# A change to a kernel

A Trainium2 kernel in raw Bass. Each change is traced through the code before it is run; then its result is given, and at the end why.

## The inputs

From the reference program:

~~~python
D_MODEL = 1024
BATCH = 1
SEQ = 256
DEPTH = 2
HEAD_DIM = 64
A_HEADS = 8
B_HEADS = 4
C_HEADS = 4
A_WIDTH = A_HEADS * HEAD_DIM
B_WIDTH = B_HEADS * HEAD_DIM
C_WIDTH = C_HEADS * HEAD_DIM
MIX_WIDTH = A_WIDTH + B_WIDTH + C_WIDTH
MOBA_BLOCK = 256
MOBA_TOPK = 3
MOBA_QCHUNK = 128
RET_CHUNK = 256
MLSTM_CHUNK = 128
PAD_MULT = 256
CONV_K = 4
RMS_EPS = 1e-6
HEAD_NORM_EPS = 1e-5
ROPE_BASE = 10000.0
SPLIT_SIZES = [A_WIDTH] * 4 + [B_WIDTH] * 4 + [C_WIDTH] * 5 + [C_HEADS, C_HEADS]
N_IN = sum(SPLIT_SIZES)
DEPTH_2 = 1
GRID_W = 64
D_MIX = D_MODEL
N_Q_HEADS = 8
N_KV_HEADS = 2
GQA_GROUP = N_Q_HEADS // N_KV_HEADS
ATTN_W = N_Q_HEADS * HEAD_DIM
KV_W = N_KV_HEADS * HEAD_DIM
LRU_W = D_MIX - ATTN_W
LRU_BLOCKS = 8
LRU_BW = LRU_W // LRU_BLOCKS
LRU_C = 8.0
CONV_W = 4
CONV_PAD_L = 2
ROPE_THETA = 10000.0
ROPE_HALF = HEAD_DIM // 2
Q_BLOCK = 128
N_EXPERTS = 32
TOP_K = 4
D_FF = D_MODEL
SWIGLU_ALPHA = 1.702
SWIGLU_LIMIT = 7.0
MOE_BLOCK = 256
NORM_EPS = 1e-5
def setup_inputs(seed=0):
    out = dict(first_inputs(seed))
    for name, value in second_inputs(seed + 1).items():
        if name != "x":
            out[name + "_2"] = value
    return out
def setup_inputs(seed=0):
    import zlib
    import numpy as np
    out = dict(_drawn_inputs(seed))
    spreads = {}
    factors = {'b_gate_2': 8.0, 'b_up_2': 24.172, 'b_down_2': 8.0}
    for name, (base, spread) in spreads.items():
        noise = np.random.default_rng([zlib.crc32(name.encode()), seed]).standard_normal(out[name].shape)
        drawn = base * np.exp(spread * noise) if base else spread * noise
        out[name] = __import__('jax').numpy.asarray(drawn.astype(out[name].dtype))
    for name, factor in factors.items():
        out[name] = (out[name] * factor).astype(out[name].dtype)
    return out
~~~

## The kernel

This version passes the check below. Parts that the changes do not touch are left out, as marked.

~~~python
from contextlib import ExitStack
import numpy as np
import concourse.bass as bass
from concourse import mybir
F32 = mybir.dt.float32
I32 = mybir.dt.int32
U32 = mybir.dt.uint32
ALU = mybir.AluOpType
ACT = mybir.ActivationFunctionType
AX = mybir.AxisListType.X
P = 128
D = 1024
S = 256
TC = S // P
KC = D // P
HD = 64
DEPTH = 2
A_HEADS, B_HEADS, C_HEADS = 8, 4, 4
# ... lines 19 to 21 left out
E = 32
TOPK = 4
T = 64
SLOTS = 6
SLOT = 4096
CAUSAL = 3 * P
LRU_C, SWIGLU_ALPHA, SWIGLU_LIMIT = 8.0, 1.702, 7.0
RMS_EPS, HEAD_EPS, NORM_EPS = 1e-6, 1e-5, 1e-5
SCALE = HD ** -0.5
IN_GROUPS = [(4096, 264), (3072, 512), (0, 512), (512, 512), (3584, 512),
# ... lines 32 to 34 left out
BLOCK2_TURNS = 6
EXPERT_LOADS = [("w_gate_2", 0), ("w_gate_2", 1), ("w_up_2", 0), ("w_up_2", 1), ("w_down_2", 0), ("w_down_2", 1)]
EXPERT_TURNS = len(EXPERT_LOADS)
TR_L, PJ_L, SC_L = 16, 18, 27
ARG_L, RES_L, POW_L = 8, 11, 3
# ... lines 40 to 46 stand in the diff
        {"norm1": 0, "conv_w": 8, "conv_b": 24, "ba": 28, "bi": 36, "lam": 44, "attn_g": 52, "lru_g": 56, "norm2": 60}.items()}
N_ROWS = DEPTH * N_ROWS1 + 68
N_PARAM_LOADS = 3 * DEPTH + 9 + 6
def shape_constants():
    f = np.float32
# ... lines 52 to 88 left out
    at, pos = {}, 0
    for k, v in t.items():
        at[k] = (pos, v.shape[1])
        pos += v.shape[1]
    return np.concatenate([v.astype(f) for v in t.values()], 1), at
def build(nc, ins, out):
    consts_at = ins["consts_at"]
    ctx = ExitStack()
    with ctx:
        def sb(name, shape, dt=F32):
            return ctx.enter_context(nc.sbuf_tensor(name, shape, dt))
        def sem(name):
            return ctx.enter_context(nc.semaphore(name))
        ring = sb("ring", [P, SLOTS + 2, SLOT])
# ... lines 103 to 107 left out
        const = sb("const", [P, ins["consts"].shape[1]])
# ... lines 109 to 111 left out
        ident, ones = K("ident"), K("ones")
        x = sb("x", [P, TC, D])
        xn = sb("xn", [P, TC, D])
# ... lines 115 to 123 left out
        roww = sb("roww", [P, D])
        qkw = sb("qkw", [P, 2, HD])
        brout = sb("brout", [P, E])
        small = sb("small", [P, 256])
# ... lines 128 to 131 left out
        mem4 = sb("mem4", [P, C_HEADS * CAUSAL])
        mem5 = sb("mem5", [P, 6 * CAUSAL])
# ... lines 134 to 138 left out
        eg = before(0, 1024, (4, S))
# ... lines 140 to 156 left out
        free_at = consts_at["swap"][0]
# ... lines 158 to 178 left out
        top_at = sb("top_at", [P, TC, 8], U32)
        n_more, n_before = sb("n_more", [P, E], I32), sb("n_before", [P, E], I32)
        at = [0]
        def piece(*shape):
            n = int(np.prod(shape))
            a = mem2[:, at[0]:at[0] + n]
# ... lines 185 to 208 stand in the diff
        w_in_slot = [sem(f"w_in_slot{i}") for i in range(SLOTS + 2)]
        w_used = sem("w_used")
        load_begun = sem("load_begun")
        x_ready = sem("x_ready")
        xn_ready = sem("xn_ready")
        xw_ready = sem("xw_ready")
        tr_ready, tr_used = sem("tr_ready"), sem("tr_used")
        pj_ready, pj_used = sem("pj_ready"), sem("pj_used")
        sc_ready, sc_used = sem("sc_ready"), sem("sc_used")
        out_ready = sem("out_ready")
        act_arg, act_res = sem("act_arg"), sem("act_res")
        pow_arg, pow_res = sem("pow_arg"), sem("pow_res")
        probs_ready = sem("probs_ready")
        qkC_ready, rotB_ready = sem("qkC_ready"), sem("rotB_ready")
# ... lines 223 to 237 stand in the diff
            def go(self, i):
                i.then_inc(self.s, 1)
                self.n += 1
            def wait(self):
                self.eng.wait_ge(self.s, self.base + self.n)
            def do(self, i):
                self.go(i)
                self.wait()
# ... lines 246 to 253 left out
        for name, key, pat in (("norm1_g_2", "norm1", "(c p) -> c p"), ("conv_w_2", "conv_w", "t (c p) -> (t c) p"),
# ... lines 255 to 258 left out
            src = ins[name][0].rearrange(pat, p=P)
# ... lines 260 to 267 left out
        slot_base = [DEPTH * n + 1 for n in in_loads]
        @block.sync
        def _(sp):
# ... lines 271 to 276 left out
            def load(slot, dst, src):
                sp.dma_start(dst, src).then_inc(w_in_slot[slot], 16)
# ... lines 279 to 281 left out
            def slot_free(turn, l):
                if turn >= SLOTS:
                    sp.wait_ge(pj_ready, l * PJ_L + (PJ_0 + 2 * (turn - SLOTS + 1)))
                elif turn in (3, 4):
                    sp.wait_ge(out_ready, l * OUT_L + (OUT_0 - 4 + turn))
                else:
                    sp.wait_ge(pj_ready, l * PJ_L + [1, 3, 5, 0, 0, 1][turn])
                sp.sem_inc(load_begun, 1)
            with sp.Fori(0, DEPTH) as l:
                w_in = ins["w_in"][bass.ds(l, 1)].rearrange("a k n -> (a k) n")
                w_out = ins["w_out"][bass.ds(l, 1)].rearrange("a k n -> (a k) n")
                for turn in range(LAYER_TURNS - 1):
                    slot_free(turn, l)
                    if turn < len(IN_GROUPS):
                        load_cols(turn % SLOTS, w_in, *IN_GROUPS[turn])
                    else:
                        load_cols(turn % SLOTS, w_out, 512 * (turn - len(IN_GROUPS)), 512)
            for turn in range(BLOCK2_TURNS):
                slot_free(turn, DEPTH)
                if turn < len(IN2_GROUPS):
# ... lines 302 to 339 stand in the diff
        def _(pool):
            def load(dst, src, s):
                pool.dma_start(dst, src).then_inc(s, 16)
            load(wr[:, :, :], ins["w_router_2"][0].rearrange("(k p) n -> p k n", p=P), wr_in)
            load(roww[:, :], ins["final_norm_w"].partition_broadcast(P), roww_in)
# ... lines 345 to 347 left out
            def power(n, count):
                pool.wait_ge(pow_arg, count)
                pool.tensor_tensor(small[:, 32:32 + n], small[:, 0:n], minus_half[:, 0:n], ALU.pow).then_inc(pow_res, 1)
# ... lines 351 to 359 left out
            pool.wait_ge(sc_ready, DEPTH * SC_L)
            pool.memset(lru_w[:, :, :], 0.0).then_inc(lru_w_zero, 1)
            power2(4)
            pool.wait_ge(x_ready, 2 * DEPTH + 4)
            load(roww[:, :], ins["norm2_g_2"][0].partition_broadcast(P), roww_in)
# ... lines 365 to 374 stand in the diff
            load(roww[:, :], ins["final_g_2"].partition_broadcast(P), roww_in)
            power2(2)
        @block.scalar
        def _(act):
            A = nc.scalar.activation
            for dst, src in param_loads[1::2]:
                act.dma_start(dst, src).then_inc(params_in, 16)
# ... lines 382 to 385 left out
            def squares(s, ready, src, unread, at=64):
                for c in range(TC):
                    act.wait_ge(s, ready + (c + 1))
                    i = A(unread[:, c, :], src[:, c, :], ACT.Square, accum_out=small[:, at + c:at + 1 + c])
                i.then_inc(act_res, 1)
            with act.Fori(0, DEPTH) as l:
# ... lines 392 to 394 left out
                def used(i):
                    i.then_inc(pj_used, 1)
# ... lines 397 to 490 left out
            for d in range(2):
                for g in range(2):
                    for h in range(2):
                        b = unit2(6 + 4 * d + 2 * g + h)
                        for j in range(2):
                            c = 2 * h + j
                            i = A(gate[d][g][:, c, :], b[:, S * j:S * (j + 1)], ACT.Tanh, scale=0.5,
                                  bias=half_b[:, 8 * g + 4 * d + c:8 * g + 4 * d + c + 1])
# ... lines 499 to 503 left out
            for pair in range(4):
# ... lines 505 to 513 left out
                for j in range(2):
                    for c in range(TC):
                        n = 2 * j + c
                        i = A(p2[:, 2 * (pair % 2) + j, S * c:S * (c + 1)], score_banks(pair)[j][:, S * c:S * (c + 1)], ACT.Exp,
                              scale=SCALE, bias=neg2[:, 4 * (pair % 2) + n:4 * (pair % 2) + n + 1],
                              accum_out=sum2[:, 4 * (pair % 2) + n:4 * (pair % 2) + n + 1])
                i.then_inc(act_res, 1)
            for dst, src in ((sqL, gate[0][0]), (sqA, ao)):
                arg2()
                A(dst[:, :, :], src[:, :, :], ACT.Square).then_inc(act_res, 1)
            squares(x_ready, 2 * DEPTH + 4, x, xn)
            arg2()
            for c in range(TC):
                i = A(expL[:, c, :], logits[:, c, :], ACT.Exp, bias=negL[:, c:c + 1])
            i.then_inc(act_res, 1)
            act.sem_inc(ex["y_out"], 1)
# ... lines 530 to 563 stand in the diff
            tp = nc.tensor.transpose
            def arrived(slot, n):
                pe.wait_ge(w_in_slot[slot], n * 16)
            def slot_cols(slot, n):
                return ring[:, slot, 0:KC * n].rearrange("p (k n) -> p k n", n=n)
# ... lines 569 to 578 left out
            def causal_scores(b, stationary, moving, r):
                mm(b[:, 0:S], stationary[r:r + HD, 0:P], moving[r:r + HD, :], start=True, stop=True)
                return mm(b[:, S:CAUSAL], stationary[r:r + HD, P:S], moving[r:r + HD, P:S], start=True, stop=True,
                          skip_group_check=True)
# ... lines 583 to 759 left out
            def tr2():
                pe.wait_ge(tr_used, tr_n[0] - 1)
                tr_n[0] += 1
                return TR[tr_n[0] % 2]
# ... lines 764 to 862 left out
            def lru_rows(n):
# ... lines 864 to 866 left out
                i.then_inc(out_ready, 1)
# ... lines 868 to 870 left out
            attn_rows((1, 3), False).then_inc(out_ready, 1)
            pe.wait_ge(act_res, DEPTH * RES_L + 14)
# ... lines 873 to 878 left out
            i.then_inc(tr_ready, 1)
            pe.wait_ge(tr_used, tr_n[0])
            lru_rows(2)
            lru_rows(3)
            def halves(f):
# ... lines 884 to 914 stand in the diff
            for c in range(TC):
                for k in range(KC):
# ... lines 917 to 1021 stand in the diff
            def bc(a, n):
                return a.unsqueeze(2).to_broadcast([a.shape[0], a.shape[1], n])
            v.wait_ge(x_in, 16)
            v.sem_inc(x_ready, 2)
            v.wait_ge(tr_ready, 1)
            v.tensor_copy(cols_all[:, 0:N_ROWS], TR[1][:, 0:N_ROWS]).then_inc(tr_used, 1)
            v.wait_ge(tr_used, 1)
            with v.Fori(0, DEPTH) as l:
# ... lines 1030 to 1032 left out
                def result(n):
                    v.wait_ge(act_res, l * RES_L + n)
                def tr(u):
                    v.wait_ge(tr_ready, l * TR_L + (u + 2))
# ... lines 1037 to 1044 left out
                def gated(out, tanh, z):
                    return stt(out=out, in0=tanh, scalar=1.0, in1=z, op0=ALU.add, op1=ALU.mult)
# ... lines 1047 to 1250 left out
            def result2():
                res.n += 1
                res.wait()
            def powered(i):
                i.then_inc(pow_arg, 1)
                n_pow[0] += 1
                v.wait_ge(pow_res, n_pow[0])
            def tr2():
                n_tr[0] += 1
                v.wait_ge(tr_ready, n_tr[0])
                return TR[n_tr[0] % 2]
            def tr2_done(i):
                i.then_inc(tr_used, 1)
            def rstd(eps):
                powered(ts(small[:, 0:2], small[:, 64:66], 1.0 / D, eps, ALU.mult, ALU.add))
# ... lines 1266 to 1461 left out
            def select(at0, at1, ready):
                st2.go(ts(sel[:, 0, :], iota[:, 0:T], at0, None, ALU.is_equal))
                ts(sel[:, 1, :], iota[:, 0:T], at1, None, ALU.is_equal).then_inc(ready, 1)
# ... lines 1465 to 1486 left out
            for k in range(TOPK):
                for c in range(TC):
                    at = top_atf[:, c, k:k + 1]
# ... lines 1490 to 1494 left out
                if k < TOPK - 1:
                    st.wait()
            result2()
            v.wait_ge(mask_ready, 1)
            st.do(tt(gates, expL, mask, ALU.mult))
            st.do(v.tensor_reduce(rsum, gates, AX, ALU.add))
            st.do(v.reciprocal(rsum, rsum))
            tt(gates, gates, bc(rsum, E), ALU.mult).then_inc(gates_ready, 1)
# ... lines 1503 to 1617 stand in the diff
        'w_gate_2', 'b_gate_2', 'w_up_2', 'b_up_2', 'w_down_2', 'b_down_2', 'final_g_2']
def kernel(**inputs):
    import concourse.bacc as _bacc
    from concourse.bass_utils import run_bass_kernel_spmd as _run
    nc = _bacc.Bacc("TRN2", target_bir_lowering=False, num_devices=1)
    arrays, args = {}, {}
    tables, where = shape_constants()
# ... lines 1625 to 1633 left out
~~~

## The check

Each version is built for the chip and then run in the instruction-level simulator with its race detector on. The run must end, and the outputs must be finite and agree with the reference within bounds. A version can fail by a data race, a semaphore race, a deadlock, NaN or inf, wrong values, a read of memory that it has not written, or a refusal by the build. The simulator fills memory that was never written with NaN and refuses most reads of bytes that still belong to an earlier tile.

## Change 1, to the kernel above

~~~diff
--- before.py
+++ after.py
@@ -40,7 +40,10 @@
 OUT_L = 4
 PJ_0, OUT_0 = 5, 2
 STEPS_L = 105
-MAIN_STEPS, PRE_STEPS, EX_STEPS = 6, 1, 8
+BLOCK_STEPS = 4
+RING = SLOTS + 2
+RING_EXPERTS = 4
+MAX_BLOCKS = 48
 N_ROWS1 = 28
 COL1 = {"norm": 0, "conv_w": 8, "conv_b": 24}
 COL2 = {k: DEPTH * N_ROWS1 + v for k, v in
@@ -185,24 +188,29 @@
             at[0] += n
             return a if len(shape) == 1 else a.rearrange("p (c n) -> p c n", c=shape[0])
         logits, mask, expL, gates, half_gates = (piece(TC, E) for _ in range(5))
-        top, top_atf, place = piece(TC, 8), piece(TC, 8), piece(TC, E + 1)
-        negL, rsum, rest = piece(TC), piece(TC), piece(TC)
+        top, top_atf, place = piece(TC, 8), piece(TC, 8), piece(TC, E)
+        negL, rsum = piece(TC), piece(TC)
         nblk, ncum = piece(E), piece(E)
+        slot_at, slot_gate = piece(TC, MAX_BLOCKS), piece(TC, MAX_BLOCKS)
+        of_expert = piece(MAX_BLOCKS)[0:2 * E, :]
+        blocks_of, block_0, block_1, slot_0, mine = (piece(1)[0:2 * E, :] for _ in range(5))
+        totals = piece(E)
+        n_total = sb("n_total", [P, 1], I32)
         gatesT = mem4[0:E, D:D + S]
+        placeT = mem4[0:E, D + S:D + 2 * S]
         bdown = mem4[0:E, 0:D]
-        bias = const[:, free_at:free_at + 2 * D].rearrange("p (m n) -> p m n", m=2)
+        bias = const[0:2 * E, free_at:free_at + D]
         xs_sb, xT, g_sb, tanh_g = (mem1[:, 512 * i:512 * (i + 1)] for i in range(4))
         u_sb, h_sb, hT_sb, y_sb = (mem3[:, 512 * i:512 * (i + 1)] for i in range(4))
-        xTx, yx_sb = mem5[:, 0:512], mem5[:, 512:1024]
-        gT, gTx = mem5[:, 1024:1280], mem5[:, 1280:1536]
+        gT = mem5[:, 1024:1280]
         sel = mem5[:, 1536:1664].rearrange("p (c n) -> p c n", c=TC)
         selg = mem5[:, 1664:1920].rearrange("p (c n) -> p c n", c=TC)
-        bsel = mem5[:, 1920:1984]
+        bsel = mem5[0:2 * E, 1920:1984]
         bank = [ctx.enter_context(nc.psum_tensor(f"bank{i}", [P, 512], F32)) for i in range(8)]
         PJ, TR, SC = bank[0:4], bank[4:6], bank[6:8]
         LB = [bank[6], bank[7], bank[4], bank[5]]
-        DB = [bank[0], bank[2], bank[6], bank[7]]
-        GB, UB, YB, XS, XTB, HTB, OB = bank[0], bank[1], bank[2], bank[3], bank[4], bank[5], bank[6:8]
+        OUT = [bank[2], bank[3], bank[6], bank[7]]
+        GXS, UXT, YHT, GTB = bank[0], bank[1], bank[4], bank[5]
         x_in, consts_in = sem("x_in"), sem("consts_in")
         ident_in = sem("ident_in")
         params_in, roww_in = sem("params_in"), sem("roww_in")
@@ -223,15 +231,15 @@
         yC_ready, yB_ready = sem("yC_ready"), sem("yB_ready")
         fills = sem("fills")
         dve_step = sem("dve_step")
-        ex_step = sem("ex_step")
         xc_ready, lru_w_in, lru_w_zero = sem("xc_ready"), sem("lru_w_in"), sem("lru_w_zero")
         qk_ready, lru_ready, y2_ready = sem("qk_ready"), sem("lru_ready"), sem("y2_ready")
-        bias_zero, bias_in, bdown_in, wr_in = sem("bias_zero"), sem("bias_in"), sem("bdown_in"), sem("wr_in")
+        bias_in, bdown_in, wr_in = sem("bias_in"), sem("bdown_in"), sem("wr_in")
         mask_ready, gates_ready, count_ready = sem("mask_ready"), sem("gates_ready"), sem("count_ready")
+        tables_ready, first_ready = sem("tables_ready"), sem("first_ready")
         out_done = sem("out_done")
         ex = {n: sem("ex_" + n) for n in
-              ("sel", "xs", "xs_out", "xt", "xt_out", "gu", "gc", "eg", "h", "ht", "ht_out", "y", "y_out",
-               "selg", "gt", "gt_out", "o", "acc", "pe", "dve", "act", "bsel")}
+              ("sel", "xs", "xs_out", "xt", "xt_out", "g", "u", "gc", "eg", "h", "ht", "ht_out", "y", "y_out",
+               "selg", "gt", "gt_out", "bsel", "out")}
         class Steps:
             def __init__(self, eng, s, base=0):
                 self.eng, self.s, self.base, self.n = eng, s, base, 0
@@ -302,38 +310,34 @@
                     load_cols(turn, ins["w_in_2"][0], *IN2_GROUPS[turn])
                 else:
                     load_cols(turn, ins["w_out_2"][0], 512 * (turn - len(IN2_GROUPS)), 512)
-            def load_expert(e, free, odd):
-                for turn, (name, h) in enumerate(EXPERT_LOADS):
-                    free(turn)
-                    src = ins[name][0, e, 512 * h:512 * h + 512, :]
-                    slot = turn + (SLOTS if odd and turn < 2 else 0)
-                    load(slot, ring[:, slot, :], src.rearrange("a (p c) n -> p (a c n)", p=P))
-            def free_of_block2(turn):
-                if turn < 4:
-                    sp.wait_ge(pj_ready, PJ_0 + DEPTH * PJ_L + [2, 4, 6, 16][turn])
+            def load_turn(e, n):
+                name, h = EXPERT_LOADS[n % EXPERT_TURNS]
+                src = ins[name][0, e, 512 * h:512 * h + 512, :]
+                load(n % RING, ring[:, n % RING, :], src.rearrange("a (p c) n -> p (a c n)", p=P))
+            def free_before_experts(n):
+                if n < 4:
+                    sp.wait_ge(pj_ready, PJ_0 + DEPTH * PJ_L + [2, 4, 6, 16][n])
+                elif n < 6:
+                    sp.wait_ge(out_ready, OUT_0 + OUT_L * DEPTH + n)
+                elif n == 6:
+                    sp.wait_ge(x_ready, 2 * DEPTH + 6)
                 else:
-                    sp.wait_ge(out_ready, OUT_0 + OUT_L * DEPTH + turn)
-            def free_of_layers(turn):
-                if turn == 0:
-                    sp.wait_ge(x_ready, 2 * DEPTH + 6)
-                elif turn == 1:
                     sp.wait_ge(out_ready, OUT_0 + OUT_L * DEPTH + 6)
+            round_turns = RING_EXPERTS * EXPERT_TURNS
+            for n in range(round_turns):
+                if n < RING:
+                    free_before_experts(n)
                 else:
-                    sp.wait_ge(w_used, turn + 1)
-            def expert_free(e, turn):
-                if turn < 2:
-                    sp.wait_ge(w_used, (e - 2) * EXPERT_TURNS + (turn + 1))
-                else:
-                    sp.wait_ge(w_used, (e - 1) * EXPERT_TURNS + (turn + 1))
+                    sp.wait_ge(w_used, n - RING + 1)
                 sp.sem_inc(load_begun, 1)
-            load_expert(slice(0, 1), free_of_block2, 0)
-            load_expert(slice(1, 2), free_of_layers, 1)
-            with sp.Fori(0, E // 2 - 1) as pair:
-                for odd in range(2):
-                    e = pair * 2 + (2 + odd)
-                    load_expert(bass.ds(e, 1), lambda turn: expert_free(e, turn), odd)
-            for c in range(TC):
-                sp.wait_ge(x_ready, 2 * DEPTH + 9 + c)
+                load_turn(slice(n // EXPERT_TURNS, n // EXPERT_TURNS + 1), n)
+            with sp.Fori(0, E // RING_EXPERTS - 1) as turn:
+                for n in range(round_turns):
+                    sp.wait_ge(w_used, turn * round_turns + (round_turns + n - RING + 1))
+                    sp.sem_inc(load_begun, 1)
+                    load_turn(bass.ds(turn * RING_EXPERTS + (RING_EXPERTS + n // EXPERT_TURNS), 1), n)
+            for c in range(TC):
+                sp.wait_ge(x_ready, 2 * DEPTH + 7 + c)
                 sp.dma_start(out[0, P * c:P * (c + 1), :], xn[:, c, :]).then_inc(out_done, 16)
             sp.wait_ge(out_done, 16 * TC)
         @block.gpsimd
@@ -365,10 +369,8 @@
             power2(20)
             power2(4)
             pool.wait_ge(x_ready, 2 * DEPTH + 6)
-            pool.memset(bias[:, :, :], 0.0).then_inc(bias_zero, 1)
-            pool.wait_ge(bias_zero, 1)
-            load(bias[0:E, 0, :], ins["b_gate_2"][0], bias_in)
-            load(bias[0:E, 1, :], ins["b_up_2"][0], bias_in)
+            load(bias[0:E, :], ins["b_gate_2"][0], bias_in)
+            load(bias[E:2 * E, :], ins["b_up_2"][0], bias_in)
             load(bdown[:, :], ins["b_down_2"][0], bdown_in)
             power2(2)
             pool.wait_ge(xn_ready, DEPTH + 2)
@@ -530,34 +532,25 @@
             act.wait_ge(ex["xs"], 1)
             by_chunk = lambda a: a.rearrange("q (p c) -> q c p", c=4)
             as_chunks = lambda a: a.rearrange("q (c p) -> q c p", c=4)
-            A(as_chunks(xs_sb), by_chunk(XS[:, :]), ACT.Copy).then_inc(ex["xs_out"], 1)
-            act.wait_ge(count_ready, 2)
-            with act.Fori(0, E) as e:
-                first = act.value_load(n_before[0:1, bass.ds(e, 1)], min_val=0, max_val=16)
-                more = act.value_load(n_more[0:1, bass.ds(e, 1)], min_val=0, max_val=3)
-                with act.If(more > 0):
-                    with act.Fori(0, more) as b:
-                        j = first + b
-                        pe_at = lambda n: act.wait_ge(ex["pe"], j * 8 + n)
-                        dve_at = lambda n: act.wait_ge(ex["dve"], j * 7 + n)
-                        pe_at(1)
-                        A(as_chunks(xs_sb), by_chunk(XS[:, :]), ACT.Copy).then_inc(ex["act"], 1)
-                        dve_at(3)
-                        A(tanh_g, g_sb, ACT.Tanh, scale=SWIGLU_ALPHA / 2).then_inc(ex["act"], 1)
-                        pe_at(5)
-                        A(hT_sb, HTB[:, :], ACT.Copy).then_inc(ex["act"], 1)
-                        pe_at(6)
-                        A(yx_sb, YB[:, :], ACT.Copy).then_inc(ex["act"], 1)
-                act.wait_ge(ex["gc"], e + 1)
+            A(as_chunks(xs_sb), by_chunk(GXS[:, :]), ACT.Copy).then_inc(ex["xs_out"], 1)
+            act.wait_ge(count_ready, 3)
+            blocks = act.value_load(n_total[0:1, 0:1], min_val=E, max_val=MAX_BLOCKS - 1)
+            with act.Fori(0, blocks) as j:
+                act.wait_ge(ex["gc"], j + 1)
                 A(tanh_g, g_sb, ACT.Tanh, scale=SWIGLU_ALPHA / 2).then_inc(ex["eg"], 1)
-                act.wait_ge(ex["xs"], e + 2)
-                A(as_chunks(xs_sb), by_chunk(XS[:, :]), ACT.Copy).then_inc(ex["xs_out"], 1)
-                act.wait_ge(ex["ht"], e + 1)
-                A(hT_sb, HTB[:, :], ACT.Copy).then_inc(ex["ht_out"], 1)
-                act.wait_ge(w_used, e * EXPERT_TURNS + EXPERT_TURNS)
-                act.wait_ge(ex["o"], e * 2 + 2)
-                A(y_sb, YB[:, :], ACT.Copy).then_inc(ex["y_out"], 1)
-            squares(x_ready, 2 * DEPTH + 6, x, ring[:, 0, 0:2 * D].rearrange("p (c d) -> p c d", c=TC))
+                act.wait_ge(ex["xs"], j + 2)
+                A(as_chunks(xs_sb), by_chunk(GXS[:, :]), ACT.Copy).then_inc(ex["xs_out"], 1)
+                act.wait_ge(ex["ht"], j + 1)
+                A(hT_sb, YHT[:, :], ACT.Copy).then_inc(ex["ht_out"], 1)
+                act.wait_ge(ex["y"], j + 1)
+                A(y_sb, YHT[:, :], ACT.Copy).then_inc(ex["y_out"], 1)
+            unread = ring[:, 0, 0:2 * D].rearrange("p (n d) -> p n d", n=4)
+            for c in range(TC):
+                act.wait_ge(ex["out"], c + 1)
+                for h in range(2):
+                    n = 2 * c + h
+                    i = A(unread[:, n, :], OUT[n][:, :], ACT.Square, scale=D ** -0.5, accum_out=small[:, 64 + n:65 + n])
+            i.then_inc(act_res, 1)
         @block.tensor
         def _(pe):
             mm = nc.tensor.matmul
@@ -884,31 +877,36 @@
                 for n in range(2):
                     i = f(n, slice(T * n, T * (n + 1)))
                 return i
-            def gather(sel):
-                for c in range(TC):
-                    i = halves(lambda n, at: mm(XS[at, :], sel[:, c, :], xn[:, c, 512 * n:512 * (n + 1)],
-                                                start=(c == 0), stop=(c == TC - 1), skip_group_check=True))
+            def gather(begun=lambda i: None):
+                for c in range(TC):
+                    for n in range(2):
+                        i = mm(GXS[T * n:T * (n + 1), :], sel[:, c, :], xn[:, c, 512 * n:512 * (n + 1)], start=(c == 0),
+                               stop=(c == TC - 1), skip_group_check=True)
+                        if c == 0 and n == 0:
+                            begun(i)
                 return i
             def turn4(dst, src):
                 for c in range(4):
                     i = tp(dst[:, P * c:P * (c + 1)], src[:, P * c:P * (c + 1)], ident)
                 return i
-            def product(dst, slot, lhs, h, done, odd):
-                w = ring[:, slot + (SLOTS if odd and slot < 2 else 0), :].rearrange("p (c n) -> p c n", c=4)
+            def product(dst, slot, lhs, h, first, last, begun=lambda i: None):
+                w = ring[:, slot, :].rearrange("p (c n) -> p c n", c=4)
                 for c in range(4):
-                    i = halves(lambda n, at: mm(dst[at, :], lhs[:, c, T * h:T * (h + 1)], w[:, c, 512 * n:512 * (n + 1)],
-                                                start=(h == 0 and c == 0), stop=(done and h == 1 and c == 3),
-                                                skip_group_check=True))
+                    for n in range(2):
+                        i = mm(dst[T * n:T * (n + 1), :], lhs[:, c, T * h:T * (h + 1)], w[:, c, 512 * n:512 * (n + 1)],
+                               start=(first and c == 0), stop=(last and c == 3), skip_group_check=True)
+                        if c == 0 and n == 0:
+                            begun(i)
                 return i
-            def biases(m):
-                return halves(lambda n, at: mm((GB, UB)[m][at, :], bsel[:, :], bias[:, m, 512 * n:512 * (n + 1)],
-                                               start=False, stop=True, skip_group_check=True))
-            def add_up(c, gT, y, banks=OB):
-                return halves(lambda n, at: mm(banks[n][:, :], gT[at, P * c:P * (c + 1)], y[at, :], start=True, stop=True))
-            def turn_gates(i=None):
-                for c in range(TC):
-                    i = tp(XS[:, P * c:P * (c + 1)], selg[:, c, :], ident)
+            def biases():
+                for m, dst in enumerate((GXS, UXT)):
+                    of = slice(E * m, E * (m + 1))
+                    i = halves(lambda n, at: mm(dst[at, :], bsel[of, :], bias[of, 512 * n:512 * (n + 1)],
+                                                start=True, stop=False, skip_group_check=True))
                 return i
+            def add_up(c):
+                return halves(lambda n, at: mm(OUT[2 * c + n][:, :], gT[at, P * c:P * (c + 1)], y_sb[at, :],
+                                               start=False, stop=False, skip_group_check=True))
             chunked = lambda a: a.rearrange("p (c q) -> p c q", c=4)
             turn_tokens(x_ready, 2 * DEPTH + 6, x)
             pe.wait_ge(wr_in, 16)
@@ -917,105 +915,108 @@
                     i = mm(PJ[0][:, E * c:E * (c + 1)], hT[:, k, P * c:P * (c + 1)], wr[:, k, :],
                            start=(k == 0), stop=(k == KC - 1), skip_group_check=True)
             i.then_inc(out_ready, 1)
+            for c in range(TC):
+                for h in range(2):
+                    mm(OUT[2 * c + h][:, :], ident, x[:, c, 512 * h:512 * (h + 1)], start=True, stop=False,
+                       skip_group_check=True)
             pe.wait_ge(mask_ready, 1)
             before = K("before")
-            mm(PJ[1][:, 0:E], before, mask[:, 0, :], start=True, stop=True)
-            mm(PJ[1][:, E:2 * E], ones, mask[:, 0, :], start=True, stop=False, skip_group_check=True)
-            mm(PJ[1][:, E:2 * E], before, mask[:, 1, :], start=False, stop=True, skip_group_check=True)
-            mm(PJ[1][:, 2 * E:3 * E], ones, mask[:, 0, :], start=True, stop=False, skip_group_check=True)
-            mm(PJ[1][:, 2 * E:3 * E], ones, mask[:, 1, :], start=False, stop=True, skip_group_check=True).then_inc(out_ready, 1)
+            counts, totals = PJ[0], PJ[1]
+            mm(counts[:, 0:E], before, mask[:, 0, :], start=True, stop=True)
+            mm(counts[:, E:2 * E], ones, mask[:, 0, :], start=True, stop=False, skip_group_check=True)
+            mm(counts[:, E:2 * E], before, mask[:, 1, :], start=False, stop=True, skip_group_check=True).then_inc(out_ready, 1)
+            mm(totals[:, 0:E], ones, mask[:, 0, :], start=True, stop=False, skip_group_check=True)
+            mm(totals[:, 0:E], ones, mask[:, 1, :], start=False, stop=True, skip_group_check=True)
+            for m in range(2):
+                for c in range(TC):
+                    i = mm(totals[E * m:E * (m + 1), E:E + 1], mask[:, c, :], ones[:, 0:1], start=(c == 0),
+                           stop=(c == TC - 1), skip_group_check=True)
+            i.then_inc(out_ready, 1)
             pe.wait_ge(gates_ready, 1)
             b = tr2()
             for c in range(TC):
                 i = tp(b[0:E, P * c:P * (c + 1)], gates[:, c, :], ident)
             i.then_inc(tr_ready, 1)
             pe.wait_ge(ex["sel"], 1)
-            gather(sel).then_inc(ex["xs"], 1)
+            gather().then_inc(ex["xs"], 1)
+            pe.wait_ge(first_ready, 1)
+            b = tr2()
+            for m in range(2):
+                i = mm(b[E * m:E * (m + 1), 0:1], before[0:E, 0:E], blocks_of[0:E, :], start=True, stop=True,
+                       skip_group_check=True)
+            i.then_inc(tr_ready, 1)
+            b = tr2()
+            for c in range(TC):
+                i = tp(b[0:E, P * c:P * (c + 1)], place[:, c, :], ident)
+            i.then_inc(tr_ready, 1)
+            pe.wait_ge(ex["xs_out"], 1)
+            turn4(UXT, xs_sb).then_inc(ex["xt"], 1)
+            pe.wait_ge(tr_used, tr_n[0] - 1)
+            pe.wait_ge(bdown_in, 16)
+            for c in range(TC):
+                for h in range(2):
+                    mm(OUT[2 * c + h][:, :], gatesT[:, P * c:P * (c + 1)], bdown[:, 512 * h:512 * (h + 1)],
+                       start=False, stop=False, skip_group_check=True)
             pe.wait_ge(tr_used, tr_n[0])
-            pe.wait_ge(bdown_in, 16)
-            for c in range(TC):
-                for h in range(2):
-                    i = mm(DB[2 * c + h][:, :], gatesT[:, P * c:P * (c + 1)], bdown[:, 512 * h:512 * (h + 1)],
-                           start=True, stop=True)
-                i.then_inc(out_ready, 1)
-                if c == 0:
-                    pe.wait_ge(ex["xs_out"], 1)
-                    turn4(XTB, xs_sb).then_inc(ex["xt"], 1)
-            pe.wait_ge(count_ready, 2)
+            pe.wait_ge(tables_ready, 1)
+            b = tr2()
+            for n, src in enumerate((placeT, gatesT)):
+                for c in range(TC):
+                    o = MAX_BLOCKS * (2 * n + c)
+                    i = mm(b[:, o:o + MAX_BLOCKS], src[:, P * c:P * (c + 1)], of_expert[0:E, :], start=True, stop=True,
+                           skip_group_check=True)
+            i.then_inc(tr_ready, 1)
+            pe.wait_ge(tr_used, tr_n[0])
+            pe.wait_ge(count_ready, 3)
             pe.wait_ge(bias_in, 32)
-            with pe.Fori(0, E // 2) as pair:
-                for odd in range(2):
-                    e = pair * 2 + odd
+            def expert_block(e, j, turn, at, last):
+                def arrived_turn(t):
+                    n = EXPERT_TURNS * at + t
+                    before_experts = slot_base[n % RING] if n % RING < SLOTS else 0
+                    arrived(n % RING, turn * (RING_EXPERTS * EXPERT_TURNS // RING) + (before_experts + n // RING + 1))
+                    return n % RING
+                def used(i):
+                    if last:
+                        i.then_inc(w_used, 1)
+                pe.wait_ge(ex["xt_out"], j + 1)
+                pe.wait_ge(ex["bsel"], j + 1)
+                biases()
+                used(product(GXS, arrived_turn(0), chunked(xT), 0, False, False))
+                product(GXS, arrived_turn(1), chunked(xT), 1, False, True).then_inc(ex["g"], 1)
+                used(product(UXT, arrived_turn(2), chunked(xT), 0, False, False, used))
+                product(UXT, arrived_turn(3), chunked(xT), 1, False, True).then_inc(ex["u"], 1)
+                pe.wait_ge(ex["gc"], j + 1)
+                pe.wait_ge(ex["sel"], j + 2)
+                gather(used).then_inc(ex["xs"], 1)
+                pe.wait_ge(ex["y_out"], j + 1)
+                pe.wait_ge(ex["gt_out"], j + 1)
+                add_up(0)
+                pe.wait_ge(ex["h"], j + 1)
+                turn4(YHT, h_sb).then_inc(ex["ht"], 1)
+                add_up(1)
+                pe.wait_ge(ex["xs_out"], j + 2)
+                turn4(UXT, xs_sb).then_inc(ex["xt"], 1)
+                pe.wait_ge(ex["ht_out"], j + 1)
+                used(product(YHT, arrived_turn(4), chunked(hT_sb), 0, True, False))
+                product(YHT, arrived_turn(5), chunked(hT_sb), 1, False, True).then_inc(ex["y"], 1)
+                pe.wait_ge(ex["selg"], j + 1)
+                for c in range(TC):
+                    i = tp(GTB[:, P * c:P * (c + 1)], selg[:, c, :], ident)
+                    i.then_inc(ex["gt"], 1) if c else used(i)
+            with pe.Fori(0, E // RING_EXPERTS) as turn:
+                for at in range(RING_EXPERTS):
+                    e = turn * RING_EXPERTS + at
                     first = pe.value_load(n_before[0:1, bass.ds(e, 1)], min_val=0, max_val=16)
                     more = pe.value_load(n_more[0:1, bass.ds(e, 1)], min_val=0, max_val=3)
-                    def weights(turn):
-                        if turn >= 2:
-                            arrived(turn, e + (slot_base[turn] + 1))
-                        elif odd:
-                            arrived(SLOTS + turn, pair + 1)
-                        else:
-                            arrived(turn, pair + (slot_base[turn] + 1))
                     with pe.If(more > 0):
                         with pe.Fori(0, more) as b:
-                            j = first + b
-                            up = lambda i: i.then_inc(ex["pe"], 1)
-                            act_at = lambda n: pe.wait_ge(ex["act"], j * 4 + n)
-                            dve_at = lambda n: pe.wait_ge(ex["dve"], j * 7 + n)
-                            dve_at(1)
-                            up(gather(sel))
-                            act_at(1)
-                            up(turn4(XTB, xs_sb))
-                            dve_at(2)
-                            pe.wait_ge(ex["bsel"], e + 1)
-                            for turn in range(4):
-                                weights(turn)
-                                product((GB, UB)[turn // 2], turn, chunked(xTx), turn % 2, False, odd)
-                                if turn % 2:
-                                    up(biases(turn // 2))
-                            turn_gates()
-                            dve_at(4)
-                            up(turn4(HTB, h_sb))
-                            act_at(3)
-                            pe.wait_ge(ex["y_out"], e + 1)
-                            for h in range(2):
-                                weights(4 + h)
-                                i = product(YB, 4 + h, chunked(hT_sb), h, True, odd)
-                            up(i)
-                            act_at(4)
-                            dve_at(5)
-                            up(add_up(0, gTx, yx_sb))
-                            up(add_up(1, gTx, yx_sb, (XTB, HTB)))
-                    pe.wait_ge(ex["xt_out"], e + 1)
-                    pe.wait_ge(ex["bsel"], e + 1)
-                    for turn in range(4):
-                        weights(turn)
-                        product((GB, UB)[turn // 2], turn, chunked(xT), turn % 2, False, odd).then_inc(w_used, 1)
-                        if turn == 1:
-                            biases(0)
-                    biases(1).then_inc(ex["gu"], 1)
-                    pe.wait_ge(ex["sel"], e + 2)
-                    gather(sel).then_inc(ex["xs"], 1)
-                    pe.wait_ge(ex["y_out"], e + 1)
-                    pe.wait_ge(ex["gt_out"], e + 1)
-                    add_up(0, gT, y_sb).then_inc(ex["o"], 1)
-                    pe.wait_ge(ex["xs_out"], e + 2)
-                    turn4(XTB, xs_sb).then_inc(ex["xt"], 1)
-                    pe.wait_ge(ex["h"], e + 1)
-                    turn4(HTB, h_sb).then_inc(ex["ht"], 1)
-                    pe.wait_ge(ex["ht_out"], e + 1)
-                    for h in range(2):
-                        weights(4 + h)
-                        product(YB, 4 + h, chunked(hT_sb), h, True, odd).then_inc(w_used, 1)
-                        if h == 0:
-                            pe.wait_ge(ex["acc"], e * 2 + 1)
-                            add_up(1, gT, y_sb).then_inc(ex["o"], 1)
-                            pe.wait_ge(ex["selg"], e + 1)
-                            turn_gates().then_inc(ex["gt"], 1)
-            pe.wait_ge(ex["y_out"], E + 1)
-            pe.wait_ge(ex["gt_out"], E + 1)
-            add_up(0, gT, y_sb).then_inc(ex["o"], 1)
-            pe.wait_ge(ex["acc"], 2 * E + 1)
-            add_up(1, gT, y_sb).then_inc(ex["o"], 1)
+                            expert_block(e, e + first + b, turn, at, False)
+                    expert_block(e, e + first + more, turn, at, True)
+            blocks = pe.value_load(n_total[0:1, 0:1], min_val=E, max_val=MAX_BLOCKS - 1)
+            pe.wait_ge(ex["y_out"], blocks + 1)
+            pe.wait_ge(ex["gt_out"], blocks + 1)
+            for c in range(TC):
+                add_up(c).then_inc(ex["out"], 1)
         @block.vector
         def _(v):
             tt, ts, stt = v.tensor_tensor, v.tensor_scalar, v.scalar_tensor_tensor
@@ -1503,115 +1504,92 @@
             v.wait_ge(gates_ready, 1)
             st.go(ts(half_gates, gates, 0.5, None, ALU.mult))
             v.wait_ge(out_ready, OUT_0 + OUT_L * DEPTH + 7)
-            st.go(v.memset(place[:, :, E:E + 1], -1.0))
-            st.do(stt(out=place[:, :, 0:E], in0=PJ[1][:, 0:2 * E].rearrange("p (c e) -> p c e", c=2), scalar=1.0, in1=mask,
+            st.do(stt(out=place, in0=PJ[0][:, 0:2 * E].rearrange("p (c e) -> p c e", c=2), scalar=1.0, in1=mask,
                       op0=ALU.add, op1=ALU.mult))
-            st.do(ts(place[:, :, 0:E], place[:, :, 0:E], -1.0, None, ALU.add))
+            st.do(ts(place, place, -1.0, None, ALU.add))
             st2 = st
             select(place[:, 0, 0:1], place[:, 1, 0:1], ex["sel"])
-            st.do(ts(nblk, PJ[1][:, 2 * E:3 * E], float(T), None, ALU.is_gt))
+            v.wait_ge(out_ready, OUT_0 + OUT_L * DEPTH + 8)
+            st.go(v.tensor_copy(mine, PJ[1][0:2 * E, E:E + 1]))
+            st.do(v.tensor_copy(totals, PJ[1][:, 0:E]))
+            st.do(ts(blocks_of, mine, float(T), 1.0, ALU.is_gt, ALU.add))
             for b in range(2, S // T):
-                st.do(stt(out=nblk, in0=PJ[1][:, 2 * E:3 * E], scalar=float(T * b), in1=nblk, op0=ALU.is_gt, op1=ALU.add))
+                i = stt(out=blocks_of, in0=mine, scalar=float(T * b), in1=blocks_of, op0=ALU.is_gt, op1=ALU.add)
+                i.then_inc(first_ready, 1) if b == S // T - 1 else st.do(i)
+            b = tr2()
+            tr2_done(v.tensor_copy(gatesT, b[0:E, 0:S]))
+            b = tr2()
+            first = b[0:2 * E, 0:1]
+            st.go(v.tensor_copy(block_0, first))
+            st.go(tt(block_1, blocks_of, first, ALU.add))
+            tr2_done(ts(slot_0, first, float(T), None, ALU.mult))
+            st.wait()
+            v.wait_ge(tr_used, n_tr[0])
+            blocks = iota[:, 0:MAX_BLOCKS]
+            st.do(ts(of_expert, blocks[0:2 * E, :], block_0, None, ALU.is_ge))
+            stt(out=of_expert, in0=blocks[0:2 * E, :], scalar=block_1, in1=of_expert, op0=ALU.is_lt, op1=ALU.mult).then_inc(tables_ready, 1)
+            b = tr2()
+            tr2_done(ts(placeT, b[0:E, 0:S], slot_0[0:E, :], None, ALU.add))
+            st.go(tt(bsel[:, :], ident[0:2 * E, 0:1].to_broadcast([2 * E, T]), ident[0:2 * E, E:E + 1].to_broadcast([2 * E, T]),
+                     ALU.add))
+            v.wait_ge(ex["xt"], 1)
+            v.tensor_copy(xT, UXT[:, :]).then_inc(ex["xt_out"], 1)
+            st.wait()
+            v.sem_inc(ex["bsel"], 1)
+            st.go(v.memset(y_sb, 0.0))
+            st.go(v.memset(gT, 0.0))
+            st.do(ts(nblk, totals, float(T), None, ALU.is_gt))
+            for b in range(2, S // T):
+                st.do(stt(out=nblk, in0=totals, scalar=float(T * b), in1=nblk, op0=ALU.is_gt, op1=ALU.add))
             st.do(v.tensor_tensor_scan(ncum, ones[:, 0:E], nblk, 0.0, ALU.mult, ALU.add))
             v.tensor_copy(n_more[:, :], nblk).then_inc(count_ready, 1)
             tt(n_before[:, :], ncum, nblk, ALU.subtract).then_inc(count_ready, 1)
+            ts(n_total[:, :], ncum[:, E - 1:E], float(E), None, ALU.add).then_inc(count_ready, 1)
             b = tr2()
-            tr2_done(v.tensor_copy(gatesT, b[0:E, 0:S]))
-            st.go(v.memset(y_sb, 0.0))
-            st.go(v.memset(gT, 0.0))
-            v.tensor_copy(bsel[:, :], ident[:, 0:1].to_broadcast([P, T])).then_inc(ex["bsel"], 1)
-            for c in range(TC):
-                v.wait_ge(out_ready, OUT_0 + OUT_L * DEPTH + 8 + c)
+            tables = b[:, 0:4 * MAX_BLOCKS].rearrange("p (n c j) -> p n c j", n=2, c=TC)
+            st.go(stt(out=slot_at, in0=blocks.unsqueeze(1).to_broadcast([P, TC, MAX_BLOCKS]), scalar=-float(T),
+                      in1=tables[:, 0, :, :], op0=ALU.mult, op1=ALU.add))
+            tr2_done(ts(slot_gate, tables[:, 1, :, :], 0.5, None, ALU.mult))
+            st.wait()
+            v.wait_ge(tr_used, n_tr[0])
+            v.wait_ge(count_ready, 3)
+            v.sem_inc(ex["gt_out"], 1)
+            blocks = v.value_load(n_total[0:1, 0:1], min_val=E, max_val=MAX_BLOCKS - 1)
+            st_main = st.base + st.n
+            with v.Fori(0, blocks) as j:
+                st2 = Steps(v, dve_step, j * BLOCK_STEPS + st_main)
+                v.wait_ge(ex["xs"], j + 1)
+                select(slot_at[:, 0, bass.ds(j + 1, 1)], slot_at[:, 1, bass.ds(j + 1, 1)], ex["sel"])
+                for c in range(TC):
+                    i = ts(selg[:, c, :], iota, slot_at[:, c, bass.ds(j, 1)], slot_gate[:, c, bass.ds(j, 1)], ALU.is_equal,
+                           ALU.mult)
+                    i.then_inc(ex["selg"], 1) if c else st2.go(i)
+                v.wait_ge(ex["g"], j + 1)
+                ts(g_sb, GXS[:, :], SWIGLU_LIMIT, None, ALU.min).then_inc(ex["gc"], 1)
+                v.wait_ge(ex["eg"], j + 1)
+                st2.go(gated(g_sb, tanh_g, g_sb))
+                v.wait_ge(ex["u"], j + 1)
+                st2.do(ts(u_sb, UXT[:, :], SWIGLU_LIMIT, -SWIGLU_LIMIT, ALU.min, ALU.max))
+                stt(out=h_sb.rearrange("q (c p) -> q p c", c=4), in0=u_sb.rearrange("q (p c) -> q p c", c=4), scalar=1.0,
+                    in1=g_sb.rearrange("q (p c) -> q p c", c=4), op0=ALU.add, op1=ALU.mult).then_inc(ex["h"], 1)
+                of = of_expert[0:2 * E, bass.ds(j + 1, 1)].to_broadcast([2 * E, T])
+                v.tensor_copy(bsel[:, :], of).then_inc(ex["bsel"], 1)
+                v.wait_ge(ex["xt"], j + 2)
+                v.tensor_copy(xT, UXT[:, :]).then_inc(ex["xt_out"], 1)
+                v.wait_ge(ex["gt"], j + 1)
+                v.tensor_copy(gT, GTB[:, 0:S]).then_inc(ex["gt_out"], 1)
+                assert st2.n == BLOCK_STEPS, f"BLOCK_STEPS = {st2.n}"
+            res.n += 1
+            res.wait()
+            powered(stt(out=small[:, 0:2], in0=small[:, 64:68:2], scalar=NORM_EPS, in1=small[:, 65:69:2], op0=ALU.add,
+                        op1=ALU.add))
+            v.wait_ge(roww_in, 48)
+            for c in range(TC):
                 for h in range(2):
-                    part = x[:, c, 512 * h:512 * (h + 1)]
-                    st.go(tt(part, part, DB[2 * c + h][:, :], ALU.add))
-                st.wait()
-                if c == 0:
-                    v.wait_ge(ex["xt"], 1)
-                    v.tensor_copy(xT, XTB[:, :]).then_inc(ex["xt_out"], 1)
-            v.sem_inc(ex["gt_out"], 1)
-            def select_gates(at, e):
-                for c in range(TC):
-                    i = ts(selg[:, c, :], iota, at[c], half_gates[:, c, bass.ds(e, 1)], ALU.is_equal, ALU.mult)
-                    yield i
-            def hidden(ready, gc_ready, up_ready, tanh_ready):
-                i = ts(g_sb, GB[:, :], SWIGLU_LIMIT, None, ALU.min)
-                gc_ready(i)
-                tanh_ready()
-                st2.go(gated(g_sb, tanh_g, g_sb))
-                up_ready()
-                st2.do(ts(u_sb, UB[:, :], SWIGLU_LIMIT, -SWIGLU_LIMIT, ALU.min, ALU.max))
-                stt(out=h_sb.rearrange("q (c p) -> q p c", c=4), in0=u_sb.rearrange("q (p c) -> q p c", c=4), scalar=1.0,
-                    in1=g_sb.rearrange("q (p c) -> q p c", c=4), op0=ALU.add, op1=ALU.mult).then_inc(ready, 1)
-            def add_sums(c, ready, banks=OB):
-                for n in range(2):
-                    i = tt(x[:, c, 512 * n:512 * (n + 1)], x[:, c, 512 * n:512 * (n + 1)], banks[n][:, :], ALU.add)
-                    i.then_inc(ready, 1) if n else st2.go(i)
-            st_main = st.base + st.n
-            with v.Fori(0, E) as e:
-                first = v.value_load(n_before[0:1, bass.ds(e, 1)], min_val=0, max_val=16)
-                more = v.value_load(n_more[0:1, bass.ds(e, 1)], min_val=0, max_val=3)
-                st2 = Steps(v, ex_step, first * EX_STEPS + e * PRE_STEPS)
-                st2.go(v.tensor_copy(rest, place[:, :, bass.ds(e, 1)].rearrange("p c a -> p (c a)")))
-                assert st2.n == PRE_STEPS
-                with v.If(more > 0):
-                    with v.Fori(0, more) as b:
-                        j = first + b
-                        st2 = Steps(v, ex_step, j * EX_STEPS + (e * PRE_STEPS + PRE_STEPS))
-                        done = ex["dve"]
-                        pe_at = lambda n: v.wait_ge(ex["pe"], j * 8 + n)
-                        act_at = lambda n: v.wait_ge(ex["act"], j * 4 + n)
-                        st2.wait()
-                        st2.do(ts(rest, rest, -float(T), None, ALU.add))
-                        select(rest[:, 0:1], rest[:, 1:2], done)
-                        for i in select_gates([rest[:, 0:1], rest[:, 1:2]], e):
-                            st2.go(i)
-                        pe_at(2)
-                        v.tensor_copy(xTx, XTB[:, :]).then_inc(done, 1)
-                        pe_at(3)
-                        hidden(done, lambda i: i.then_inc(done, 1), lambda: pe_at(4), lambda: (act_at(2), st2.wait()))
-                        pe_at(5)
-                        v.tensor_copy(gTx, XS[:, 0:S]).then_inc(done, 1)
-                        pe_at(7)
-                        add_sums(0, done)
-                        pe_at(8)
-                        add_sums(1, done, (XTB, HTB))
-                        assert st2.n == EX_STEPS, f"EX_STEPS = {st2.n}"
-                v.wait_ge(ex_step, (first + more) * EX_STEPS + (e * PRE_STEPS + PRE_STEPS))
-                st2 = Steps(v, dve_step, e * MAIN_STEPS + st_main)
-                v.wait_ge(ex["xs"], e + 1)
-                select(place[:, 0, bass.ds(e + 1, 1)], place[:, 1, bass.ds(e + 1, 1)], ex["sel"])
-                for c, i in enumerate(select_gates([place[:, 0, bass.ds(e, 1)], place[:, 1, bass.ds(e, 1)]], e)):
-                    i.then_inc(ex["selg"], 1) if c else st2.go(i)
-                v.wait_ge(ex["gu"], e + 1)
-                hidden(ex["h"], lambda i: i.then_inc(ex["gc"], 1), lambda: None, lambda: (v.wait_ge(ex["eg"], e + 1), st2.wait()))
-                v.tensor_copy(bsel[:, :], ident[:, bass.ds(e + 1, 1)].to_broadcast([P, T])).then_inc(ex["bsel"], 1)
-                v.wait_ge(ex["xt"], e + 2)
-                v.tensor_copy(xT, XTB[:, :]).then_inc(ex["xt_out"], 1)
-                v.wait_ge(ex["o"], e * 2 + 1)
-                add_sums(0, ex["acc"])
-                v.wait_ge(ex["o"], e * 2 + 2)
-                add_sums(1, ex["acc"])
-                v.wait_ge(ex["gt"], e + 1)
-                v.tensor_copy(gT, XS[:, 0:S]).then_inc(ex["gt_out"], 1)
-                assert st2.n == MAIN_STEPS, f"MAIN_STEPS = {st2.n}"
-            st = Steps(v, dve_step, st_main + E * MAIN_STEPS)
-            st2 = st
-            v.wait_ge(ex["o"], 2 * E + 1)
-            add_sums(0, ex["acc"])
-            v.wait_ge(ex["acc"], 2 * E + 1)
-            v.sem_inc(x_ready, 1)
-            v.wait_ge(ex["o"], 2 * E + 2)
-            add_sums(1, ex["acc"])
-            v.wait_ge(ex["acc"], 2 * E + 2)
-            v.sem_inc(x_ready, 1)
-            result2()
-            rstd(NORM_EPS)
-            v.wait_ge(roww_in, 48)
-            for c in range(TC):
-                i = stt(out=xn[:, c, :], in0=x[:, c, :], scalar=small[:, 32 + c:33 + c], in1=roww[:, :], op0=ALU.mult,
-                        op1=ALU.mult)
-                i.then_inc(x_ready, 1)
+                    part = slice(512 * h, 512 * (h + 1))
+                    i = stt(out=xn[:, c, part], in0=OUT[2 * c + h][:, :], scalar=small[:, 32 + c:33 + c], in1=roww[:, part],
+                            op0=ALU.mult, op1=ALU.mult)
+                    i.then_inc(x_ready, 1) if h else i.then_inc(dve_step, 1)
 _INS = ['x', 'norm_w', 'w_in', 'conv_w', 'conv_b', 'gate_bias', 'ret_norm_w', 'mlstm_norm_w', 'w_out', 'final_norm_w',
         'norm1_g_2', 'w_in_2', 'q_norm_g_2', 'k_norm_g_2', 'conv_w_2', 'conv_b_2', 'lru_wa_2', 'lru_ba_2', 'lru_wi_2',
         'lru_bi_2', 'lru_lam_2', 'attn_out_g_2', 'lru_out_g_2', 'w_out_2', 'norm2_g_2', 'w_router_2', 'b_router_2',
~~~

### Trace

1. Hunks in order.
- Constants: `BLOCK_STEPS`=4, `RING`=8, `RING_EXPERTS`=4, `MAX_BLOCKS`=48.
- Buffers: new pieces of `mem2`, `placeT` in `mem4`, `bias` and `bsel` on 64 partitions. `OUT` = banks 2,3,6,7; `GXS` 0, `UXT` 1, `YHT` 4, `GTB` 5.
- Semaphores: `tables_ready`, `first_ready`, `ex["g"]`, `ex["u"]`, `ex["out"]` come; `ex_step`, `bias_zero`, and of `ex` `gu`, `o`, `acc`, `pe`, `dve`, `act` go.
- SP: loads circulate through 8 slots. Pool: no bias memset.
- ACT: one loop over `n_total` blocks; squares read `OUT`.
- PE: residual, down bias and experts accumulate in `OUT`; `expert_block`. DVE: block tables, one loop, final norm from PSUM.

2. Ring, SP side. Loads 0..7 use `free_before_experts`, whose values 2,4,6,16, out+4, out+5, x+6, out+6 equal the removed ones. Load 8 waits `w_used` 1, load 23 waits 16. In the Fori, turn 0 n=0 waits 24-8+1=17; turn 6 n=23 waits 144+24+23-8+1=184, for load 191 into slot 7. 24 is a multiple of 8, so slots repeat.

3. Ring, PE side. `arrived` gets `turn*3 + base + n//8 + 1`. n=0 gives `slot_base+1`, as removed; n=6 on slot 6 gives 1; n=23, turn 7 gives 21+2+1=24, the 24th load of slot 7. Releases in a last block: end of product 0; first matmul of product 2 (frees turn 1); end of product 2; first gather matmul (turn 3); end of product 4; first `tp` (turn 5). That is six, in order. The Trainium skill's TensorE page says matmuls complete in program order, so a release on the next matmul covers the earlier product. Non-last blocks release nothing, and their repeated waits see an unchanged count.

4. Block numbering. Does `j` on PE agree with ACT and DVE? PE uses `e+first+b`, then `e+first+more`, with `first` the exclusive sum of extra blocks. If expert 0 has 1 extra: j=0,1, then expert 1 starts at 1+1=2. The end is 32+sum = `n_total`. 1024 assignments at 64 per block give at most 15 extras, hence 47; `j+1` reaches 47 within 48 columns.

5. Tables. `blocks_of` = 1+(n>64)+(n>128)+(n>192) on 64 rows, from matmuls putting the same counts on partitions 0-31 and 32-63. These clear bits in bank 1 only after the `totals[:, 0:E]` group ended; its data stays. `before[0:E,0:E]` yields exclusive sums on both halves. `of_expert` is one-hot in e for each block. `placeT` adds 64*B_e, and the table minus 64*j gives place-64*(j-B_e); unrouted tokens give at most -1. Past the total, the table is 0-64*j, negative. `slot_gate` is half the gate, matching the missing 0.5 in `gated`. Initial `bsel` sums ident columns 0 and 32: the one-hots of expert 0.

6. TR handshake. Let gates be number N. PE: N+1 (`first`) waits used N-1; N+2 (place) waits N; N+3 (tables) follows a wait for N+2. DVE consumes gates, first, place, tables in that order. The layout `48*(2n+c)` matches `"p (n c j)"`. The PE wait for N+3 precedes any use of banks 4 and 5 as `YHT`/`GTB`.

7. Same-engine reads on DVE. Last `blocks_of` write carries `first_ready`, not `dve_step`; is its read in `block_1` ordered? DVE first waits for N+1, which PE made after `first_ready`. `of_expert` is read in the loop after N+3, which PE made after `tables_ready`. `slot_0` is covered by the `tr_used` wait. `slot_at`, `slot_gate` have `st.wait()` and `tr_used`. All close.

8. Preamble banks. Bank 0 counts are consumed under `st.do` before `ex["sel"]`, then gathered over. Bank 1 is copied to `mine` and `totals` under waits before `first_ready`; `turn4(UXT...)` is later. Banks 2,3,6,7 take the identity matmuls after the `turn_tokens(x_ready, 2 * DEPTH + 6, x)` call; its body is left out, but it takes the value the old code used for finished x.

9. Accumulation in `OUT`. Identity with start=True sets all bits on 128 partitions of each bank. The down bias and `add_up` use start=False; no later start=True touches 2,3,6,7. `add_up` puts rows 0-63 and rows 64-127 into different banks, so the row-tile collision of the Trainium skill's PSUM page does not arise. No stop is ever set; that page gives last_mm no observable effect.

10. `biases`: K=32 at partition 0 into bank 0, at partition 32 into bank 1, outputs at 0 and 64. Bits are cleared per quadrant, so the halves do not disturb each other. Products follow with start=False. Start partitions are legal tile positions, and bias rows 0-63 are all loaded (`bias_in` 32), so the memset is not needed.

11. One block, j=0. PE waits `xt_out` 1, `bsel` 1; products give g=1, u=1. DVE has done sel=2 and selg=1, then gc=1; ACT eg=1; DVE writes u and h=1. PE gather needs gc 1 and sel 2, giving xs=2; ACT gives xs_out=2. PE waits y_out 1 (the kept `sem_inc`), gt_out 1, h 1, does ht, then xt=2; ACT ht_out=1; PE y=1, gt=1. DVE xt_out=2, gt_out=2. No wait is on something behind itself. A middle j shifts every number by j. The end wants y_out and gt_out = blocks+1, both reached.

12. Overwrites in the loop. GXS: DVE's read by gc, ACT's by xs_out j+2 before the next biases. UXT: DVE's read for u by h, for xT by xt_out. YHT: y_out, then ht_out. GTB: gt_out. `sel` by xs, `selg` by the previous gt, `bsel` by u, `xT` by xt, `gT` by gt after both `add_up`, `y_sb` by y, `h_sb` by the xt wait, which follows the turn of h. `xs_sb` and `hT_sb` are rewritten after later PE increments. DVE steps: sel, selg, gated, u = 4.

13. `y_sb` and `gT` zeroing: `st.do` follows the memsets and `gt_out` is raised after it, so PE's first `add_up` adds zeros.

14. Tail. `add_up(c)` raises out; ACT squares with scale D**-0.5 into `small` 64..67. DVE adds 64,66 to 65,67 plus eps, waits the power, writes `xn`. ACT and DVE are ordered by `act_res`. Slot 0 scratch was last read by PE before `out`. `x_ready` now runs to +7, +8, matching SP's `7 + c`. PE's gathers of `xn` precede `out`.

15. Space. `placeT` ends at 1024+512=1536, exactly the width of `mem4`. `mem2` pieces total 761 columns; the declaration of `mem2` is left out, so its room cannot be confirmed. Added SBUF is 4 bytes for `n_total`.

16. Weighing. No fault was found. The riskiest new access is the `OUT` accumulation, held across the whole loop and read by ACT; `act.wait_ge(ex["out"], c + 1)` closes it. Remaining risk sits in left-out lines: the size of `mem2`, earlier uses of `mem4`'s tail, and registers on PE. Forecast: it passes.

Verdict before the run: it passes the check (chance of passing: 80 in 100).

### Result

The version passed the check. It also gave the right result on a Trainium2 chip.

## Why change 1 passed

A near version failed with a data race:

~~~text
PsumBankConflict: PSUM bank conflict (core 0): DVE READ(bank1) and the earlier PE WRITE(bank1) both use PSUM bank 1, partitions 0-31, and nothing orders them: the earlier instruction is PE instruction #1076 and engine DVE is only synchronized with PE instructions through #1074.
Prior Instruction I-1815 :  PE Matmult out=[dt.float32@bank1_set+64:[[512, 128], [1, 32]]] in=[dt.float32@mem2_set+96:[[1040, 128], [1, 32]], dt.float32@const_set+128:[[4000, 128], [1, 128]]] start_tensor_calc=False stop_tensor_calc=True tile_size=(128, 128) tile_position=(0, 0) 
[cut]
~~~

From that version to this one (the hunks that bear on the fault; 6 others are left out):

~~~diff
--- before.py
+++ after.py
@@ -194,5 +194,6 @@
         slot_at, slot_gate = piece(TC, MAX_BLOCKS), piece(TC, MAX_BLOCKS)
         of_expert = piece(MAX_BLOCKS)[0:2 * E, :]
-        blocks_of, block_0, block_1, slot_0 = (piece(1)[0:2 * E, :] for _ in range(4))
+        blocks_of, block_0, block_1, slot_0, mine = (piece(1)[0:2 * E, :] for _ in range(5))
+        totals = piece(E)
         n_total = sb("n_total", [P, 1], I32)
         gatesT = mem4[0:E, D:D + S]
@@ -919,13 +922,13 @@
             pe.wait_ge(mask_ready, 1)
             before = K("before")
-            counts = PJ[1]
+            counts, totals = PJ[0], PJ[1]
             mm(counts[:, 0:E], before, mask[:, 0, :], start=True, stop=True)
             mm(counts[:, E:2 * E], ones, mask[:, 0, :], start=True, stop=False, skip_group_check=True)
             mm(counts[:, E:2 * E], before, mask[:, 1, :], start=False, stop=True, skip_group_check=True).then_inc(out_ready, 1)
-            mm(counts[:, 2 * E:3 * E], ones, mask[:, 0, :], start=True, stop=False, skip_group_check=True)
-            mm(counts[:, 2 * E:3 * E], ones, mask[:, 1, :], start=False, stop=True, skip_group_check=True)
+            mm(totals[:, 0:E], ones, mask[:, 0, :], start=True, stop=False, skip_group_check=True)
+            mm(totals[:, 0:E], ones, mask[:, 1, :], start=False, stop=True, skip_group_check=True)
             for m in range(2):
                 for c in range(TC):
-                    i = mm(counts[E * m:E * (m + 1), 3 * E:3 * E + 1], mask[:, c, :], ones[:, 0:1], start=(c == 0),
+                    i = mm(totals[E * m:E * (m + 1), E:E + 1], mask[:, c, :], ones[:, 0:1], start=(c == 0),
                            stop=(c == TC - 1), skip_group_check=True)
             i.then_inc(out_ready, 1)
@@ -1505,5 +1505,5 @@
             st.go(ts(half_gates, gates, 0.5, None, ALU.mult))
             v.wait_ge(out_ready, OUT_0 + OUT_L * DEPTH + 7)
-            st.do(stt(out=place, in0=PJ[1][:, 0:2 * E].rearrange("p (c e) -> p c e", c=2), scalar=1.0, in1=mask,
+            st.do(stt(out=place, in0=PJ[0][:, 0:2 * E].rearrange("p (c e) -> p c e", c=2), scalar=1.0, in1=mask,
                       op0=ALU.add, op1=ALU.mult))
             st.do(ts(place, place, -1.0, None, ALU.add))
@@ -1511,5 +1511,6 @@
             select(place[:, 0, 0:1], place[:, 1, 0:1], ex["sel"])
             v.wait_ge(out_ready, OUT_0 + OUT_L * DEPTH + 8)
-            totals, mine = PJ[1][:, 2 * E:3 * E], PJ[1][0:2 * E, 3 * E:3 * E + 1]
+            st.go(v.tensor_copy(mine, PJ[1][0:2 * E, E:E + 1]))
+            st.do(v.tensor_copy(totals, PJ[1][:, 0:E]))
             st.do(ts(blocks_of, mine, float(T), 1.0, ALU.is_gt, ALU.add))
             for b in range(2, S // T):
~~~

The place most easily broken is the counting preamble. PE finishes the per-chunk counts, raises `out_ready` and goes straight on to the totals, while DVE wakes on that increment and reads the counts. In the near version both lay in `PJ[1]`. The message names the pair: a DVE read of bank 1, and a PE matmul at column 64 with `mask` and `ones` as operands. That matmul is the second `mm(counts[:, 2 * E:3 * E], ...)`. DVE was synchronized only through PE #1074, and the write is #1076. The columns are disjoint (0 to 63 against 64 to 95), but the bank and partitions are the same.

Here `counts, totals = PJ[0], PJ[1]` separates them: `place` reads bank 0 while PE writes bank 1. PE next writes bank 0 in `gather()`, behind `ex["sel"]`, which follows the `st.do` on `place`. DVE reads bank 1 only after the next `out_ready` step, copies `mine` and `totals` to SBUF under `st.do`, and only later raises `first_ready`. PE waits for that before `turn4(UXT, xs_sb)` rewrites bank 1.

The rule, that two engines may not use one PSUM bank and quadrant unordered whatever the columns, is in the Trainium skill's PSUM page and in the message.

The trace in hindsight. The forecast was right. Step 8 decided it: bank 0 is consumed before `ex["sel"]`, and bank 1 is copied out before `first_ready`. It did not say that DVE's read of bank 0 overlaps PE's writes of the totals, the pair that the bank split exists for. The recounts hold: loads up to 191, `w_used` 184, 24 arrivals in slot 7, six releases, 47 blocks at most, 761 columns of `mem2`, `mem4` ending at 1536. Step 15 left the size of `mem2` open; the message prints a row of 1040, so 761 fit. Step 8 also rested on the left-out body of `turn_tokens`, and step 16 left open earlier uses of `mem4` and PE registers; the pass shows no fault there.

To carry over. When a semaphore is raised partway through a run of matmuls, check which bank the matmuls after the increment write. If the woken engine reads that bank and the same quadrant, disjoint columns do not help; a separate bank, a later increment, or a PE wait for that read before those matmuls cures it.
